# A change to a kernel

A Trainium2 kernel in Tile. Each change is traced through the code before it is run; then its result is given, and at the end why.

## The inputs

From the reference program:

~~~python
D_MODEL = 2048
BATCH = 1
SEQ = 256
DEPTH = 1
N_FOX_HEADS = 8
FOX_HEAD_DIM = D_MODEL // 16
FOX_WIDTH = N_FOX_HEADS * FOX_HEAD_DIM
N_MLSTM_HEADS = 4
MLSTM_V_DIM = D_MODEL // 8
MLSTM_QK_DIM = MLSTM_V_DIM // 2
MLSTM_WIDTH = N_MLSTM_HEADS * MLSTM_V_DIM
MLSTM_QK_WIDTH = N_MLSTM_HEADS * MLSTM_QK_DIM
MIX_WIDTH = FOX_WIDTH + MLSTM_WIDTH
CONV_WIDTH = 4
D_FF = ((8 * D_MODEL // 3 + 255) // 256) * 256
Q_BLOCK = 128
MLSTM_CHUNK = 64
N_ADA = 9
ALPHA = (2 * DEPTH) ** 0.25
BETA = (8 * DEPTH) ** -0.25
LN_EPS = 1e-5
COL_FOX_Q = 0
COL_FOX_K = COL_FOX_Q + FOX_WIDTH
COL_FOX_V = COL_FOX_K + FOX_WIDTH
COL_FOX_F = COL_FOX_V + FOX_WIDTH
COL_MLSTM_Q = COL_FOX_F + N_FOX_HEADS
COL_MLSTM_K = COL_MLSTM_Q + MLSTM_QK_WIDTH
COL_MLSTM_V = COL_MLSTM_K + MLSTM_QK_WIDTH
COL_MLSTM_I = COL_MLSTM_V + MLSTM_WIDTH
COL_MLSTM_F = COL_MLSTM_I + N_MLSTM_HEADS
COL_MLSTM_O = COL_MLSTM_F + N_MLSTM_HEADS
IN_WIDTH = COL_MLSTM_O + MLSTM_WIDTH
_drawn_inputs = setup_inputs
def setup_inputs(seed: int = 0) -> dict:
    key = jax.random.key(seed)
    ks = jax.random.split(key, 24)
    f32 = jnp.float32
    def nrm(k, shape, s):
        return jax.random.normal(k, shape, f32) * s
    D = D_MODEL
    return {
        'x': nrm(ks[0], (BATCH, SEQ, D), 1.0),
        'c': nrm(ks[1], (BATCH, D), 1.0),
        'w_ada': nrm(ks[2], (DEPTH, D, N_ADA * D), 0.1 * D ** -0.5),
        'b_ada': nrm(ks[3], (DEPTH, N_ADA * D), 0.01),
        'ffn1_w_in': nrm(ks[4], (DEPTH, D, 2 * D_FF), D ** -0.5),
        'ffn1_w_out': nrm(ks[5], (DEPTH, D_FF, D), BETA * D_FF ** -0.5),
        'ln1_g': 1.0 + nrm(ks[6], (DEPTH, D), 0.05),
        'ln1_b': nrm(ks[7], (DEPTH, D), 0.02),
        'w_in': nrm(ks[8], (DEPTH, D, IN_WIDTH), D ** -0.5),
        'fox_f_bias': jnp.linspace(1.0, 6.0, N_FOX_HEADS, dtype=f32)[None, :] + nrm(ks[9], (DEPTH, N_FOX_HEADS), 0.1),
        'mlstm_conv_w': nrm(ks[10], (DEPTH, CONV_WIDTH, 2 * MLSTM_QK_WIDTH), CONV_WIDTH ** -0.5),
        'mlstm_conv_b': nrm(ks[11], (DEPTH, 2 * MLSTM_QK_WIDTH), 0.02),
        'mlstm_i_bias': nrm(ks[12], (DEPTH, N_MLSTM_HEADS), 0.1),
        'mlstm_f_bias': jnp.linspace(3.0, 6.0, N_MLSTM_HEADS, dtype=f32)[None, :] + nrm(ks[13], (DEPTH, N_MLSTM_HEADS), 0.1),
        'mlstm_norm_g': 1.0 + nrm(ks[14], (DEPTH, MLSTM_WIDTH), 0.05),
        'w_out': nrm(ks[15], (DEPTH, MIX_WIDTH, D), BETA * MIX_WIDTH ** -0.5),
        'ln2_g': 1.0 + nrm(ks[16], (DEPTH, D), 0.05),
        'ln2_b': nrm(ks[17], (DEPTH, D), 0.02),
        'ffn2_w_in': nrm(ks[18], (DEPTH, D, 2 * D_FF), D ** -0.5),
        'ffn2_w_out': nrm(ks[19], (DEPTH, D_FF, D), BETA * D_FF ** -0.5),
        'ln3_g': 1.0 + nrm(ks[20], (DEPTH, D), 0.05),
        'ln3_b': nrm(ks[21], (DEPTH, D), 0.02),
    }
def setup_inputs(seed=0):
    import zlib
    import numpy as np
    out = dict(_drawn_inputs(seed))
    spreads = {}
    factors = {'b_ada': 5.098,
     'mlstm_conv_b': 7.331,
     'mlstm_i_bias': 200.0,
     'mlstm_norm_g': 6.076,
     'ln2_b': 2.802,
     'ln3_b': 2.772}
    for name, (base, spread) in spreads.items():
        noise = np.random.default_rng([zlib.crc32(name.encode()), seed]).standard_normal(out[name].shape)
        drawn = base * np.exp(spread * noise) if base else spread * noise
        out[name] = __import__('jax').numpy.asarray(drawn.astype(out[name].dtype))
    for name, factor in factors.items():
        out[name] = (out[name] * factor).astype(out[name].dtype)
    return out
~~~

## The kernel

This version passes the check below. Parts that the changes do not touch are left out, as marked.

~~~python
from contextlib import ExitStack, contextmanager
import concourse.bass as bass
import concourse.tile as tile
from concourse import mybir
from concourse._compat import with_exitstack
F32 = mybir.dt.float32
F32R = mybir.dt.float32r
AF = mybir.ActivationFunctionType
ALU = mybir.AluOpType
AX = mybir.AxisListType
PSUM = bass.MemoryType.PSUM
P = 128
T = 256
D = 2048
KD = D // P
DFF = 5632
KF = DFF // P
ALPHA = 2.0 ** 0.25
EPS = 1e-5
NFH = 8
NMH = 4
MV = 256
C_FQ, C_FK, C_FV = 0, 1024, 2048
C_MQ, C_MK, C_MV, C_MO = 3080, 3592, 4104, 5136
QK_SCALE = 128.0 ** -0.5
NEG = -1.0e30
# ... lines 27 to 34 left out
):
    nc = tc.nc
    V, S, G_, PE, SP = nc.vector, nc.scalar, nc.gpsimd, nc.tensor, nc.sync
    cst = ctx.enter_context(tc.tile_pool(name="cst", bufs=1))
    wp = ctx.enter_context(tc.tile_pool(name="wp", bufs=1))
    def gap(pool, nbytes, name):
        pool.tile([P, nbytes // 4], F32, tag=name, name=name)
    wp.tile([P, 4, 520], F32, tag="raw", bufs=3, name="raw_place")
    gap(wp, 320, "gap_hi")
    wp.tile([P, 1024], F32R, tag="hi", bufs=6, name="hi_place")
    wp.tile([P, 10], F32, tag="sums", bufs=4, name="sums_place")
    wp.tile([P, 2, 3], F32, tag="nm", bufs=4, name="nm_place")
    wp.tile([P, 1024], F32R, tag="lo", bufs=6, name="lo_place")
    ap = ctx.enter_context(tc.tile_pool(name="ap", bufs=1))
    sm = ctx.enter_context(tc.tile_pool(name="sm", bufs=2))
    pm = ctx.enter_context(tc.tile_pool(name="pm", bufs=5, space=PSUM))
    pa = ctx.enter_context(tc.tile_pool(name="pa", bufs=3, space=PSUM))
    def mm_tile(name):
        return pm.tile([P, 512], F32, tag="mm", name=name)
    def aux_tile(name):
        return pa.tile([P, 512], F32, tag="aux", name=name)
    ident = cst.tile([P, P], F32, name="ident")
# ... lines 57 to 59 left out
    tri = ap.tile([P, 2 * P], F32, tag="ahi", name="tri")
# ... lines 61 to 63 left out
    trir = cst.tile([P, 2 * P], F32R, name="trir")
# ... lines 65 to 67 left out
    crow = ap.tile([KD, P], F32, tag="alo", name="crow")
    SP.dma_start(crow, c[0].rearrange("(k p) -> k p", p=P))
    res = cst.tile([P, 2, D], F32, name="res")
    for a in range(2):
        SP.dma_start(res[:, a, :], x[0, a * P:(a + 1) * P, :])
    csil = cst.tile([P, KD], F32, name="csil")
# ... lines 74 to 76 left out
    bcol = cst.tile([P, 9, KD], F32, name="bcol")
    mhalf = cst.tile([P, 8], F32, name="mhalf")
    G_.memset(mhalf, -0.5)
    def load_bcol():
        brow = ap.tile([72, 2, P], F32, tag="ahi", name="brow")
        SP.dma_start(brow, b_ada[0].rearrange("(h r p) -> r h p", h=2, p=P))
        bps = aux_tile("bps")
        for i in range(2):
            PE.transpose(bps[:, i * 72:(i + 1) * 72], brow[:, i, :], ident[:72, :72])
        V.tensor_copy(bcol.rearrange("p v k -> p (v k)"), bps[:, :144])
        for v in (1, 4, 7):
            V.tensor_scalar_add(bcol[:, v, :], bcol[:, v, :], 1.0)
    gbias = cst.tile([P, 16], F32, name="gbias")
    hcol = cst.tile([P, 8, 6], F32, name="hcol")
    def load_mixer_smalls():
        hrow = ap.tile([6, 1024], F32, tag="acc", name="hrow")
# ... lines 93 to 106 left out
    def pinned():
        with ExitStack() as s:
            for i in pin.values():
                s.enter_context(tc.issue_after(i))
            yield
    def split(src, hi, lo):
        S.copy(hi, src)
        return V.tensor_tensor(out=lo, in0=src, in1=hi.bitcast(F32), op=ALU.subtract)
    scsh = cst.tile([P, 9, KD], F32, name="scsh")
    gate = cst.tile([P, D], F32, name="gate")
    def pair_cols(v, j):
        return w_ada[0, :, v * D:(v + 2) * D].rearrange("k (v n) -> k v n", v=2)[:, :, j * 512:(j + 1) * 512]
    def ada_acc(acc, raw, k):
        if k == 0:
            V.tensor_scalar_mul(acc, raw, csil[:, k:k + 1])
        else:
            V.scalar_tensor_tensor(out=acc, in0=raw, scalar=csil[:, k:k + 1], in1=acc,
                                   op0=ALU.mult, op1=ALU.add)
    def ada_split(acc, tag):
        ahi = ap.tile([P, 512], F32R, tag="ahi", name=f"ahi{tag}")
        alo = ap.tile([P, 512], F32R, tag="alo", name=f"alo{tag}")
        split(acc, ahi, alo)
        return ahi, alo
    def ada_sum(parts, tag):
        bc = aux_tile(f"bc{tag}")
        for i in range(2):
            PE.matmul(bc, onesr, parts[i], start=i == 0, stop=i == 1)
        return bc
    def ada_pair(v, js):
        for j in js:
            src = pair_cols(v, j)
            acc = ap.tile([P, 2, 512], F32, tag="acc", name=f"acc{v}_{j}")
            for k in range(KD):
                raw = ap.tile([P, 2, 512], F32, tag="araw", bufs=2, name=f"ar{v}_{j}_{k}")
# ... lines 141 to 143 left out
            for i in range(2):
# ... lines 145 to 148 left out
                dg = ap.tile([P, 4, P], F32, tag="alo", name=f"dg{v}_{j}_{i}")
# ... lines 150 to 154 left out
    def ada_gate(v, s):
        for j in range(2):
            c0 = v * D + j * 1024
            acc = ap.tile([P, 1024], F32, tag="acc", name=f"acc{v}_{j}")
            for k in range(KD):
                raw = ap.tile([P, 1024], F32, tag="araw", bufs=2, name=f"ar{v}_{j}_{k}")
# ... lines 161 to 175 left out
    PAUSE = 1
    def ada_queue(*parts):
        def gen():
            for p in parts:
                yield from p
                parts_done[0] += 1
                yield PAUSE
        ada_left["g"] = gen()
    parts_done = [0]
    owed = [0]
    def pump(n):
        owed[0] += n
        while owed[0] >= 1:
            with pinned():
                got = next(ada_left["g"], 0)
            if got is PAUSE:
                break
            owed[0] -= 1
    def need(n):
        while parts_done[0] < n and next(ada_left["g"], 0) != 0:
            owed[0] = 0
    def rsqrt(dst, vv):
        n = vv.shape[-1]
        gap(sm, n * 4, f"rq{n}")
        G_.tensor_tensor(out=dst, in0=vv, in1=mhalf[:, :n], op=ALU.pow)
    def together(*gens):
        gens = list(gens)
        while gens:
            gens = [g for g in gens if next(g, 0) is None]
    def row_std(mv, rs, st):
        V.bn_aggr(mv, st)
        yield
        V.tensor_scalar_add(mv[:, 1:2], mv[:, 1:2], EPS)
        yield
        rsqrt(rs, mv[:, 1:2])
        yield
    def small(n, tag, name):
        return (wp if tag == "sums" else sm).tile([P, n], F32, tag=tag, bufs=4, name=name)
    def stat_tile(tag):
        return sm.tile([P, 4, 6], F32, tag="st", bufs=6, name=f"st_{tag}")
    seq = [0]
    def ntag():
        seq[0] += 1
        return str(seq[0])
    def modulate_both(v, j, rs, xT):
        xf = npool.tile([P, 4, T], F32, tag="xf", name=f"xf{ntag()}")
# ... lines 222 to 242 left out
    def modulate_tile(v, a, k0, nk, rs, xT, xs=None, on_v=False):
        ts_ = slice(a * P, (a + 1) * P)
        n = npool.tile([P, nk * P], F32, tag="n", bufs=2, name=f"n_{ntag()}")
# ... lines 246 to 255 left out
        xf = npool.tile([P, nk, P], F32, tag="xf" if xs is None else "xe", bufs=2 if xs is None else 6,
# ... lines 257 to 268 left out
        hi, lo = (x[:, k0:k0 + nk, ts_] for x in xT)
        S.copy(hi, xf)
        yield
        yield V.tensor_tensor(out=lo, in0=xf, in1=hi.bitcast(F32), op=ALU.subtract)
    def new_xT(tag):
        return (xp.tile([P, KD, T], F32R, name=f"xhi_{tag}"), xp.tile([P, KD, T], F32R, name=f"xlo_{tag}"))
    def load_w(src, nk, w, name, by_parts=False, behind=None, into=None):
        raw = wp.tile([P, nk, w], F32, tag="raw", bufs=3, name=f"raw_{name}")
# ... lines 277 to 280 left out
        for q in range(nk // h):
# ... lines 282 to 293 left out
            hi = wp.tile([P, h, w], F32R, tag="hi", bufs=6, name=f"hi_{name}{q}")
            lo = wp.tile([P, h, w], F32R, tag="lo", bufs=6, name=f"lo_{name}{q}")
# ... lines 296 to 301 left out
    def mm3(o, ah, al, bh, bl, start, stop):
        PE.matmul(o, ah, bh, start=start, stop=False)
        PE.matmul(o, ah, bl, start=False, stop=False)
        PE.matmul(o, al, bh, start=False, stop=stop)
    def cols_form_a(src, c0, outs, xT, name, npump, halves=(0, 1)):
        xhi, xlo = xT
        for kh in halves:
            for k8, hi, lo in load_w(src[kh * 1024:(kh + 1) * 1024, c0:c0 + 256], 8, 256, f"{name}_{kh}"):
                k = kh * 8 + k8
                for f in range(2):
                    fs = slice(f * P, (f + 1) * P)
                    mm3(outs[f], hi[:, fs], lo[:, fs], xhi[:, k, :], xlo[:, k, :],
                        k == 8 * halves[0], k == 8 * halves[-1] + 7)
            npump()
    def ffn_in(w, xT, hT, j0, tag, npump):
        for j in range(j0, DFF // 256):
            ps = [mm_tile(f"gu_{tag}{j}_{f}") for f in range(2)]
            for gu in range(2):
                last = gu and j == DFF // 256 - 1
                cols_form_a(w, gu * DFF + j * 256, [p[:, gu * T:(gu + 1) * T] for p in ps], xT,
                            f"{tag}i{j}_{gu}", (lambda: None) if last else npump)
            for f in range(2):
                sg = sm.tile([P, T], F32, tag="sg", bufs=2, name=f"sg_{tag}{j}_{f}")
                S.activation(sg, ps[f][:, :T], AF.Silu)
                pin["h"] = V.tensor_tensor(out=hT[:, 2 * j + f, :], in0=sg, in1=ps[f][:, T:], op=ALU.mult).ins
        for _ in range(2):
            npump()
    def out_proj(w, rows, nk, tag, npump, finish, before=None, turned=False, spare=None):
        st = [stat_tile(f"{tag}{a}") for a in range(2)]
        nheld = 4 if spare else 3
        col = 0
        late = []
        def catch_up(n):
            while n and late:
                if next(late[0], 0) == 0:
                    late.pop(0)
                else:
                    n -= 1
        for width in (1024, 512, 512):
            nb, kn = width // 512, 2048 // width
            nu = nk // kn
            us = list(range(nu))
            if turned:
                us = us[nu // 2:] + us[nu // 4:nu // 2] + us[:nu // 4]
            ps = {(a, b): mm_tile(f"o_{tag}{col}{a}{b}") for b in range(nb) for a in range(2)}
            lastg = col + width == D
            held = []
            def products(a, args):
                ts_ = slice(a * P, (a + 1) * P)
                for k, hh, hl, hi, lo in args:
                    for b in range(nb):
                        mm3(ps[a, b], hh[:, ts_], hl[:, ts_], hi[:, b * 512:(b + 1) * 512],
                            lo[:, b * 512:(b + 1) * 512], k == us[0] * kn, k == us[-1] * kn + kn - 1)
            def add_up(a, ps=ps, col=col, bs=range(nb)):
                for b in bs:
                    cs = slice(col + b * 512, col + (b + 1) * 512)
                    r = res[:, a, cs]
                    V.tensor_tensor(out=ps[a, b], in0=ps[a, b], in1=gate[:, cs], op=ALU.mult)
                    yield
                    V.scalar_tensor_tensor(out=r, in0=r, scalar=ALPHA, in1=ps[a, b],
                                           op0=ALU.mult, op1=ALU.add)
                    yield
                    V.bn_stats(st[a][:, col // 512 + b, :], r)
                    yield
# ... lines 366 to 389 left out
            if lastg:
                catch_up(99)
                finish(lambda a: products(a, held), add_up, st)
            else:
                col += width
    def ln_params(g, b, tag):
        lg = lnp.tile([P, D], F32, tag="lg", name=f"lg_{tag}")
        lb = lnp.tile([P, D], F32, tag="lb", name=f"lb_{tag}")
        SP.dma_start(lg, g.to_broadcast([P, D]))
        SP.dma_start(lb, b.to_broadcast([P, D]))
        return lg, lb
# ... lines 401 to 440 left out
    def boundary(add_up, st, lgb, v, tag, xT, entry, nk, raws):
# ... lines 442 to 446 left out
        def w_hi():
            k = len(ws)
            hi = wp.tile([P, 1024], F32R, tag="hi", bufs=6, name=f"hi_{tag}e{k}")
            S.copy(hi, raws[k // 2][:, k % 2, :])
            ws.append((k, hi, wp.tile([P, 1024], F32R, tag="lo", bufs=6, name=f"lo_{tag}e{k}")))
        def w_lo(k):
            V.tensor_tensor(out=ws[k][2], in0=raws[k // 2][:, k % 2, :], in1=ws[k][1].bitcast(F32), op=ALU.subtract)
# ... lines 454 to 526 left out
            def first(a, j):
                r = res[:, a, j * 1024:(j + 1) * 1024]
                V.scalar_tensor_tensor(out=r, in0=r, scalar=mv[a][:, 0:1], in1=lgb[0][:, j * 1024:(j + 1) * 1024],
                                       op0=ALU.subtract, op1=ALU.mult)
            def second(a, c0, c1):
                r = res[:, a, c0:c1]
                V.scalar_tensor_tensor(out=r, in0=r, scalar=rs[a], in1=lgb[1][:, c0:c1], op0=ALU.mult, op1=ALU.add)
                SP.dma_start(out[0, a * P:(a + 1) * P, c0:c1], r)
# ... lines 535 to 547 left out
        def split_products(a, k, hi, lo, start, stop):
            ts_ = slice(a * P, (a + 1) * P)
            for b in range(2):
                bs = slice(b * 512, (b + 1) * 512)
                mm3(ps[a, b], xT[0][:, k, ts_], xT[1][:, k, ts_], hi[:, bs], lo[:, bs], start, stop)
# ... lines 553 to 566 left out
    def entry_of(load, got, u0, u1):
        for u in range(u0, u1):
            got[u] = []
            for item in load(u):
                got[u].append(item)
                yield
    R_F, R_IN, R_OUT, R_MX, R_A, R_B = 1.25, 1.2, 1, 1.42, 1.05, .6
    NP = 2
    right = dict(side="right")
    def at(rate):
        return lambda: pump(rate)
    NE = 24
    class Rows:
        def __init__(self, early, late):
            self.parts = early, late
        def __getitem__(self, key):
            p, f, t = key
            a, b = (f.start, f.stop) if isinstance(f, slice) else (f, f + 1)
            assert b <= NE or a >= NE
            r = self.parts[a >= NE][p, a % NE if a < NE else a - NE:b if b <= NE else b - NE, t]
            return r if isinstance(f, slice) else r[:, 0, :]
    hp = tc.alloc_tile_pool(name="hp1", bufs=1)
    h_late = hp.tile([P, KF - NE, T], F32, name="hT1b")
    h0 = [hp.tile([P, 2, T], F32R, name=f"h0_{i}") for i in range(2)]
    hp_early = tc.alloc_tile_pool(name="hp1e", bufs=1)
    hT = Rows(hp_early.tile([P, NE, T], F32, name="hT1a"), h_late)
    ep = tc.alloc_tile_pool(name="ep1", bufs=1)
    xp = tc.alloc_tile_pool(name="xp1", bufs=1, **right)
    npool = tc.alloc_tile_pool(name="np1", bufs=1, **right)
    xT = new_xT("f1")
    W1 = ffn1_w_in[0]
    def first_columns(j, acc, mb, ws, shifts=None):
        cps = aux_tile(f"cp{j}"), mm_tile(f"cq{j}")
        def column(q):
            cp = cps[q % 2][:, q:q + 2]
            qs = slice(q * P, (q + 1) * P)
            for v in range(2):
                if shifts is None:
                    PE.matmul(cp[:, v:v + 1], acc[:, v, qs], ones[:, 0:1], start=True, stop=True)
                elif v:
                    PE.matmul(cp[:, 1:2], acc[:, qs], ones[:, 0:1], start=True, stop=True)
                else:
                    PE.matmul(cp[:, 0:1], shifts[:, qs], ones[0:1, 0:1], start=True, stop=True)
            k = 4 * j + q
            V.tensor_tensor(out=scsh[:, 0:2, k:k + 1], in0=cp.unsqueeze(2), in1=bcol[:, 0:2, k:k + 1], op=ALU.add)
# ... lines 612 to 623 left out
    def first_ada0(ws):
        src = pair_cols(0, 0)
        acc = gate[:, :512]
        part = mm_tile("row0")
        shifts = ap.tile([P, 2, 512], F32, tag="acc", name="shifts")[0:1, 0, :]
        spots = [hT[:, 4 * i:4 * i + 4, :].rearrange("p f t -> p (f t)") for i in range(KF // 4)] + [gate[:, 1024:]]
        spots = [r.rearrange("p (v n) -> p v n", v=2) for r in spots]
        for k in range(KD):
            if k in (12, 13):
                raw = ap.tile([P, 2, 512], F32, tag="araw", bufs=2, name=f"ar0_0_{k}")
            elif k == 14:
                next(ws)
                raw = ep.tile([P, 2, 512], F32, tag="aw", name=f"ar0_0_{k}")
# ... lines 637 to 654 left out
    def first_ada(j):
        src = pair_cols(0, j)
        if j % 2:
            acc = ap.tile([P, 2, 512], F32, tag="acc", name=f"acc0_{j}")
        else:
            acc = gate[:, :1024].rearrange("p (v n) -> p v n", v=2)
        for k in range(KD):
            where, tag, n = (ep, "aw", 1) if k % 3 == 2 else (ap, "araw", 2)
            raw = where.tile([P, 2, 512], F32, tag=tag, bufs=n, name=f"ar0_{j}_{k}")
# ... lines 664 to 677 left out
    NS = 12
    def first_part(f0, f1):
        if f0 < KF:
            return hT[:, f0:f1, :]
        return gate[:, 1024 + (f0 - KF) * T:1024 + (f1 - KF) * T].rearrange("p (f t) -> p f t", t=T)
    def first_w(j, i):
        c0 = (i % 2) * DFF + i // 2 * 512
        for k, hi, lo in load_w(W1[j * 512:(j + 1) * 512, c0:c0 + 512], 4, 512, f"s{j}_{i}",
                                not i + j):
            yield 4 * j + k, hi, lo
    def first_in(j, i, ws):
# ... lines 689 to 697 left out
        for b, ps in enumerate(pss):
# ... lines 699 to 704 left out
            if j == 3 and gu:
                for f in range(f0, f0 + 2):
                    sg = sm.tile([P, T], F32, tag="sg", bufs=2, name=f"sgs{f}")
# ... lines 708 to 710 left out
    def ws_halves():
        it = first_w(0, 0)
        for _ in range(2):
            ws.extend(next(it) for _ in range(2))
            yield
# ... lines 716 to 739 left out
                    s.enter_context(tc.issue_after(x_cast[0]))
                    s.enter_context(tc.issue_after(pin["x"]))
                first_in(j, i, ws if i + j == 0 else first_w(j, i))
            for _ in range((2, 1, 2, 1, 2, 2, 1, 2, 1, 2, 1, 0)[i] if j < 3 else i not in (4, 9, 11)):
                with pinned():
                    next(fa, 0)
            if j == 3 and i > 2:
                pump(R_F)
    npool.release()
    ep.release()
    ffn_in(W1, xT, hT, NS, "f1", at(R_IN))
    xp.release()
    lnp = tc.alloc_tile_pool(name="ln1", bufs=1, **right)
    lgb = ln_params(ln1_g, ln1_b, "1")
    for t in ("hhi", "hlo"):
        lnp.tile([P, 2, T], F32R, tag=t, bufs=6, name=f"{t}_place")
    gap(lnp, 320, "gap_h")
    need(1)
    W = w_in[0]
    def mo_raw(u):
        raw = wp.tile([P, 2, 1024], F32, tag="raw", bufs=3, name=f"raw_mo{u}")
        SP.dma_start(raw, W[u * 256:(u + 1) * 256, C_MO:C_MO + 1024].rearrange("(k p) n -> p k n", p=P))
        return raw
    def mo_load(u):
        for k, hi, lo in load_w(W[u * 256:(u + 1) * 256, C_MO:C_MO + 1024], 2, 1024, f"mo_{u}", u == 3):
            yield 2 * u + k, hi, lo
    ent = {}
    def finish1(products, add_up, st):
        need(2)
        products(0)
        products(1)
        ent["dead"].release()
        hp.release()
        ent["xp"] = tc.alloc_tile_pool(name="xp2", bufs=1)
        gap(ent["xp"], 544, "gap_x")
        ent["np"] = tc.alloc_tile_pool(name="np2", bufs=1)
        ent["f"] = (add_up, st)
    def h_rows(k):
        if first:
            hhi, hlo = first.pop()
        else:
            hhi = lnp.tile([P, 2, T], F32R, tag="hhi", bufs=6, name=f"hh{ntag()}")
            hlo = lnp.tile([P, 2, T], F32R, tag="hlo", bufs=6, name=f"hl{ntag()}")
        split(hT[:, k:k + 2, :], hhi, hlo)
        return [(hhi[:, q, :], hlo[:, q, :]) for q in range(2)]
    first = [h0]
    def dead_rows():
        hp_early.release()
        ent["dead"] = dp = tc.alloc_tile_pool(name="dead", bufs=1)
        his, los = ([dp.tile([P, 2, 512], F32R, name=f"d{x}{q}") for q in range(2)] for x in ("hi", "lo"))
        for i in range(2):
            first.append([dp.tile([P, 2, T], F32R, name=f"d{x}{i}") for x in ("hh", "hl")])
        return [(his[q], [los[q]]) for q in range(2)]
    out_proj(ffn1_w_out[0], h_rows, KF, "f1", at(R_OUT), finish1, spare=dead_rows)
    xp, npool = ent["xp"], ent["np"]
    xT = new_xT("mx")
    raws = [mo_raw(u) for u in range(3)]
    mow = {}
    fence, _, xs, ws = boundary(*ent["f"], lgb, 3, "1", xT, entry_of(mo_load, mow, 3, 6), KD, raws)
    lnp.release()
    def sigmoid_table():
        q = sm.tile([P, 1], F32, tag="rq1", name="rq_table")
        tc.keep_in_program_order(S.activation(q, mhalf[:, :1], AF.Sigmoid))
    mps = {(a, b): mm_tile(f"mo{a}{b}") for a in range(2) for b in range(2)}
    with tc.issue_after(fence.ins):
        cols_1024(raws, xs, ws, mow, mo_load, mps, xT, at(R_MX), 0, 8, sigmoid_table)
    npool.release()
    xhi, xlo = xT
    mx = tc.alloc_tile_pool(name="mx", bufs=1, **right)
    yF = mx.tile([P, NFH, T], F32, tag="yF", name="yF")
    def m_tile(name, dt=F32):
        return mx.tile([P, 2, MV + 2], dt, tag="m", bufs=9, name=name)
    yM = [m_tile(f"yM{h}") for h in range(NMH)]
    og = [m_tile(f"og{h}") for h in range(NMH)]
    mask2 = mx.tile([P, 2 * P], F32, name="mask2")
    G_.memset(mask2, 0.0)
    G_.affine_select(out=mask2[:, P:], in_=mask2[:, P:], compare_op=ALU.is_ge, fill=NEG, base=0,
                     pattern=[[-1, P]], channel_multiplier=1)
    side = []
    done = set()
    def advance(n):
        for g in list(side):
            if n == 0:
                break
            got = next(g, 0)
            if got == 0:
                side.remove(g)
            n -= got is not True
    def until(names):
        while not done.issuperset(names):
            advance(NP)
    def step():
        pump(R_MX)
        advance(NP)
    def wait(names):
        while not done.issuperset(names):
            yield True
    emptied = [None]
    def cols_form_b(c0, col, ws, use, name):
        ps = {(a, b): mm_tile(f"b_{name}{col}{a}{b}") for b in range(len(ws)) for a in range(2)}
        cb = [sum(ws[:b]) for b in range(len(ws) + 1)]
        for u in range(4):
            for k4, hi, lo in load_w(W[u * 512:(u + 1) * 512, c0 + col:c0 + col + cb[-1]], 4, cb[-1],
                                     f"{name}{col}_{u}", behind=emptied[0] if u else None):
                k = u * 4 + k4
                for a in range(2):
                    ts_ = slice(a * P, (a + 1) * P)
                    for b in range(len(ws)):
                        bs = slice(cb[b], cb[b + 1])
                        mm3(ps[a, b][:, :ws[b]], xhi[:, k, ts_], xlo[:, k, ts_], hi[:, bs], lo[:, bs],
                            k == 0, k == KD - 1)
            step()
        for b in range(len(ws)):
            for a in range(2):
                emptied[0] = use(col + cb[b], a, ps[a, b], ws[b]).ins
    def log_sigmoid(dst, src):
        ab = sm.tile([P, 2, 12], F32, tag="ab", bufs=1, name="ab")
        V.scalar_tensor_tensor(out=ab, in0=src, scalar=-1.0, in1=src, op0=ALU.mult, op1=ALU.max)
        S.activation(ab, ab, AF.Exp, scale=-1.0)
        S.activation(ab, ab, AF.Ln, bias=1.0)
        V.tensor_scalar_min(dst, src, 0.0)
        V.tensor_tensor(out=dst, in0=dst, in1=ab, op=ALU.subtract)
    def cumsum_col(dst, lf, n, tag):
        ps = aux_tile(f"cc_{tag}")
        PE.matmul(ps[:, 0:n], triu1[:, :P], lf[:, 0, :], start=True, stop=True)
        PE.matmul(ps[:, n:2 * n], ones, lf[:, 0, :], start=True, stop=False)
        PE.matmul(ps[:, n:2 * n], triu1[:, :P], lf[:, 1, :], start=False, stop=True)
        V.tensor_copy(dst, ps[:, :2 * n].rearrange("p (a n) -> p a n", a=2))
    def form_a_four(c0, name, before_last=lambda: None):
        ps = [mm_tile(f"pr_{name}{i}") for i in range(2)]
        for u in range(4):
            if u == 3:
                before_last()
            for k4, hi, lo in load_w(W[u * 512:(u + 1) * 512, c0:c0 + 512], 4, 512, f"{name}{u}"):
                k = 4 * u + k4
                for f in range(4):
                    fs = slice(f * P, (f + 1) * P)
                    mm3(ps[f // 2][:, f % 2 * T:(f % 2 + 1) * T], hi[:, fs], lo[:, fs], xhi[:, k, :], xlo[:, k, :],
                        k + f % 2 == 0, k + f % 2 == KD)
            step()
        return [ps[f // 2][:, f % 2 * T:(f % 2 + 1) * T] for f in range(4)]
    gz = mx.tile([P, 2, 16], F32, name="gz")
    def use_fv(col, a, ps, w):
        wv = min(w, 1024 - col)
        out_ = S.copy(yF[:, col // P:(col + wv) // P, a * P:(a + 1) * P],
                      ps[:, :wv].rearrange("p (h n) -> p h n", n=P))
        if wv < w:
            out_ = S.copy(gz[:, a, 0:8], ps[:, wv:w])
            V.tensor_tensor(out=gz[:, a, 0:8], in0=gz[:, a, 0:8], in1=gbias[:, 0:8], op=ALU.add)
        return out_
    lg = mx.tile([P, 2, 12], F32, name="lg")
    ccol = mx.tile([P, 2, 12], F32, name="ccol")
    fcol, mcol = ccol[:, :, 0:8], ccol[:, :, 8:12]
    LO = 32
    nfrow = mx.tile([P, T], F32R, name="nfrow")
    ng = mx.tile([P, T], F32R, name="ng")
    lg2 = mx.tile([P, 2, LO + 8], F32, name="lg2")
    acol = mx.tile([P, 2, LO + 4], F32, name="acol")
    for t in (nfrow.bitcast(F32), ng.bitcast(F32), lg2, acol):
        G_.memset(t, 0.0)
    rowsel = mx.tile([P, 8], F32R, name="rowsel")
    V.tensor_tensor(out=rowsel, in0=ident[:, :8], in1=ident[:, LO:LO + 8], op=ALU.add)
    def sel(h):
        return rowsel[:, h:h + 1].to_broadcast([P, P])
    def fox_head(qs, h):
        yield from wait(["gates"])
        lps = aux_tile(f"lps{h}")
        s = mx.tile([P, 3 * P], F32, tag="s", bufs=2, name=f"s{h}")
        nm = wp.tile([P, 2, 3], F32, tag="nm", bufs=4, name=f"nm{h}")
        for qt in range(2):
            cs = slice(qt * P, P + qt * T)
            nk = P * (qt + 1)
            PE.matmul(lps[:, cs], qs[:, 0, qt * P:(qt + 1) * P], qs[:, 1, :nk], start=True, stop=False)
            PE.matmul(lps[:, cs], sel(h), nfrow[:, :nk], start=False, stop=True)
        cols = [slice(0, P), slice(P, 3 * P)]
        with tc.manual_schedule(engines={mybir.EngineType.DVE}):
            for qt, cs in enumerate(cols):
                V.scalar_tensor_tensor(out=s[:, cs], in0=lps[:, cs], scalar=fcol[:, qt, h:h + 1],
                                       in1=mask2[:, T - P * (qt + 1):], op0=ALU.add, op1=ALU.add)
            for qt, cs in enumerate(cols):
                V.tensor_reduce(out=nm[:, qt, 0:1], in_=s[:, cs], axis=AX.X, op=ALU.max, negate=True)
        for qt, cs in enumerate(cols):
            S.activation(s[:, cs], s[:, cs], AF.Exp, bias=nm[:, qt, 0:1], accum_out=nm[:, qt, 1:2])
        for qt, cs in enumerate(cols):
            V.reciprocal(nm[:, qt, 2:3], nm[:, qt, 1:2])
            S.mul(s[:, cs], s[:, cs], nm[:, qt, 2:3])
        done.add(f"qs{h}")
        yield
        tps = aux_tile(f"ptp{h}")
        for i in range(3):
            PE.transpose(tps[:, i * P:(i + 1) * P], s[:, i * P:(i + 1) * P], ident)
        if h in (2, 3):
            pT = mx.tile([P, 2, T + 4], F32, tag="u", bufs=2, name=f"pT{h}").rearrange("p a t -> p (a t)")
        else:
            pT = mx.tile([P, 3 * P], F32, tag="pT", bufs=2, name=f"pT{h}")
        S.copy(pT[:, :3 * P], tps[:, :3 * P])
        yield
        if h < 4:
            yield from wait(["fv0"])
        yps = aux_tile(f"yps{h}")
        PE.matmul(yps[:, :T], yF[:, h, :P], pT[:, :T], start=True, stop=False)
        PE.matmul(yps[:, P:T], yF[:, h, P:], pT[:, T:3 * P], start=False, stop=True)
        S.copy(yF[:, h, :], yps[:, :T])
        done.add(f"row{h}")
        yield
    for h in range(NMH):
        V.memset(yM[h][:, :, MV:], 1.0)
    def use_mv(col, a, ps, w):
        wv = min(w, 1024 - col)
        for i in range(0, wv, MV):
            out_ = S.copy(yM[(col + i) // MV][:, a, :MV], ps[:, i:i + MV])
        if wv < w:
            S.copy(gz[:, a, 12:16], ps[:, wv:wv + 4])
            out_ = S.copy(gz[:, a, 8:12], ps[:, wv + 4:w])
            V.tensor_tensor(out=gz[:, a, 8:12], in0=gz[:, a, 8:12], in1=gbias[:, 12:16], op=ALU.add)
            V.tensor_tensor(out=gz[:, a, 12:16], in0=gz[:, a, 12:16], in1=gbias[:, 8:12], op=ALU.add)
        return out_
    nacol = mx.tile([P, 2, 4], F32, name="nacol")
    em = mx.tile([P, 2, 4], F32, name="em")
    gp = [mx.tile([LO + 4, P + T], F32, name=f"gp{i}") for i in range(2)]
    def gates():
        log_sigmoid(lg, gz[:, :, 0:12])
        yield
        cumsum_col(ccol, lg, 12, "g")
        for i in (0, LO):
            V.tensor_copy(lg2[:, :, i:i + 8], lg[:, :, 0:8])
        ps = aux_tile("frow")
        PE.matmul(ps[:LO + 8, :T], lg2[:, 0, :], triu1, start=True, stop=False)
        PE.matmul(ps[:LO + 8, P:T], lg2[:, 1, :], triu1[:, :P], start=False, stop=True)
        S.mul(nfrow[:LO + 8], ps[:LO + 8, :T], -1.0)
        low = nfrow[LO:LO + 8]
        V.scalar_tensor_tensor(out=low, in0=ps[LO:LO + 8, :T], scalar=-1.0, in1=low.bitcast(F32),
                               op0=ALU.mult, op1=ALU.subtract)
        for i in (0, LO):
            V.tensor_tensor(out=acol[:, :, i:i + 4], in0=gz[:, :, 12:16], in1=mcol, op=ALU.subtract)
        V.tensor_scalar_mul(nacol, acol[:, :, 0:4], -1.0)
        yield
        aps = aux_tile("aps")
        for a in range(2):
            PE.transpose(aps[:LO + 4, a * P:(a + 1) * P], acol[:, a, :], ident)
        for i in range(2):
            V.memset(gp[i][:, :P], 0.0)
        V.tensor_scalar_max(gp[0][:, P:], aps[:LO + 4, :T], 0.0)
        for i in range(8):
            sh = 1 << i
            V.tensor_tensor(out=gp[(i + 1) % 2][:, P:], in0=gp[i % 2][:, P:],
                            in1=gp[i % 2][:, P - sh:P + T - sh], op=ALU.max)
        S.copy(ng[:LO + 4], gp[0][:, P:])
        low = ng[LO:LO + 4]
        V.tensor_tensor(out=low, in0=gp[0][LO:, P:], in1=low.bitcast(F32), op=ALU.subtract)
        for _ in range(4):
            yield
        gps = aux_tile("gps")
        for a in range(2):
            PE.transpose(gps[:, a * 4:(a + 1) * 4], gp[0][:4, P + a * P:P + (a + 1) * P], ident[:4, :4])
        V.tensor_tensor(out=em, in0=mcol, in1=gps[:, :8].rearrange("p (a n) -> p a n", a=2), op=ALU.add)
        S.activation(em, em, AF.Exp, scale=-1.0)
        done.add("gates")
        yield
    def conv_part(us, os_, i):
        for h, o in enumerate(os_):
            hc = hcol[:, 4 * i + h, :]
            u, y = us[h // 2][:, h % 2, :], o[:, i, :]
            S.activation(y, u[:, 4:4 + T], AF.Identity, bias=hc[:, 4:5], scale=hc[:, 3:4])
            for jj in range(3):
                V.scalar_tensor_tensor(out=y, in0=u[:, 1 + jj:1 + jj + T], scalar=hc[:, jj:jj + 1], in1=y,
                                       op0=ALU.mult, op1=ALU.add)
            if h % 2:
                yield
        for o in os_:
            S.activation(o[:, i, :], o[:, i, :], AF.Silu)
            if i:
                S.mul(o[:, 1, :], o[:, 1, :], QK_SCALE)
        if i:
            q = sm.tile([P, 1], F32, tag="rq1", name="rq_exp")
            S.activation(q, os_[3][:, 1, 0:1], AF.Exp, scale=0.0)
        done.add(f"conv{i}")
        yield
    ss = mx.tile([P, 2, NMH], F32, name="ss")
    def hm(h):
        return yM[h][:, :, :MV]
    def mlstm_head(o, h):
        yield from wait(["gates", "conv1"])
        qm, km = o[:, 0, :], o[:, 1, :]
        gb = aux_tile(f"gb{h}")
        sps = [aux_tile(f"sps{h}")[:, :T], gb[:, T:T + P]]
        dm = mx.tile([P, T + P], F32, tag="dm", bufs=2, name=f"dm{h}")
        PE.matmul(gb[:, :T], sel(h), ng, start=True, stop=True)
        for i in range(2):
            PE.matmul(sps[i], km[:, i * P:(i + 1) * P], qm[:, i * P:], start=True, stop=True)
        for i in range(2):
            d = dm[:, i * T:T + i * P]
            S.activation(d, gb[:, i * P:T], AF.Relu, bias=nacol[:, i, h:h + 1])
            S.activation(d, d, AF.Exp, scale=-1.0)
            V.tensor_tensor(out=d[:, :P], in0=d[:, :P], in1=triu1[:, :P], op=ALU.mult)
            V.tensor_tensor(out=d, in0=sps[i], in1=d, op=ALU.mult)
        done.add(f"o{h}")
        yield
        yield True
        nps = [aux_tile(f"nps{h}{tt}") for tt in range(2)]
        for tt in range(2):
            PE.matmul(nps[tt][:, :MV + 1], dm[:, tt * P:(tt + 1) * P], yM[h][:, 0, :MV + 1],
                      start=True, stop=tt == 0)
        PE.matmul(nps[1][:, :MV + 1], dm[:, T:], yM[h][:, 1, :MV + 1], start=False, stop=True)
        for tt in range(2):
            dn = sm.tile([P, 2], F32, tag="dn", bufs=4, name=f"dn{h}{tt}")
            V.scalar_tensor_tensor(out=dn[:, 0:1], in0=nps[tt][:, MV:MV + 1], scalar=-1.0, in1=em[:, tt, h:h + 1],
                                   op0=ALU.mult, op1=ALU.max)
            V.tensor_tensor(out=dn[:, 0:1], in0=nps[tt][:, MV:MV + 1], in1=dn[:, 0:1], op=ALU.max)
            V.reciprocal(dn[:, 1:2], dn[:, 0:1])
            S.mul(hm(h)[:, tt, :], nps[tt][:, :MV], dn[:, 1:2])
            S.activation(nps[tt][:, :MV], hm(h)[:, tt, :], AF.Square, accum_out=ss[:, tt, h:h + 1])
        done.add(f"head{h}")
        yield
    rr = mx.tile([P, 8], F32, name="rr")
    def mlstm_rms():
        yield from wait([f"head{h}" for h in range(NMH)])
        V.tensor_scalar(out=ss, in0=ss, scalar1=1.0 / MV, scalar2=EPS, op0=ALU.mult, op1=ALU.add)
        rsqrt(rr, ss.rearrange("p a n -> p (a n)"))
        done.add("rms")
        yield
    m_parts = {}
    def mlstm_out(h):
        yield from wait(["rms"])
        for tt in range(2):
            o = og[h][:, tt, :MV]
            V.scalar_tensor_tensor(out=o, in0=hm(h)[:, tt, :], scalar=rr[:, tt * 4 + h:tt * 4 + h + 1],
                                   in1=o, op0=ALU.mult, op1=ALU.mult)
        yield
        yp = aux_tile(f"ytp{h}")
        for tt in range(2):
            for b in range(2):
                PE.transpose(yp[:, b * T + tt * P:b * T + (tt + 1) * P],
                             og[h][:, tt, b * P:(b + 1) * P], ident)
        his, los = (m_tile(f"y{i}_{h}", F32R) for i in "hl")
        for b in range(2):
            hi, lo = m_parts[h, b] = his[:, b, :MV], los[:, b, :MV]
            y, g = yp[:, b * T:(b + 1) * T], hcol[:, 2 * h + b, 5:6]
            S.activation(hi, y, AF.Copy, scale=g)
            V.scalar_tensor_tensor(out=lo, in0=y, scalar=g, in1=hi.bitcast(F32), op0=ALU.mult, op1=ALU.subtract)
            done.add(f"row{8 + 2 * h + b}")
        yield
    for a in range(2):
        for h in range(NMH):
            emptied[0] = S.activation(og[h][:, a, :MV], mps[a, h // 2][:, h % 2 * MV:(h % 2 + 1) * MV],
                                      AF.Sigmoid).ins
    cols_form_b(C_FV, 512, [256, 264], use_fv, "fv")
    cols_form_b(C_MV, 512, [256, 264], use_mv, "mv")
    side.append(gates())
    cols_form_b(C_MV, 0, [512], use_mv, "mv")
    def new_qk(name, before):
        until(before)
        return mx.tile([P, 2, T], F32, tag="qk", bufs=4, name=name)
    def fox_heads(h0, name, before):
        qs = {}
        def queries():
            for h in range(h0, h0 + 4):
                qs[h] = new_qk(f"qs{h}", before(h))
                S.mul(qs[h][:, 0, :], psq[h - h0], QK_SCALE)
        psq = form_a_four(C_FQ + h0 * P, f"f{name}")
        psk = form_a_four(C_FK + h0 * P, f"f{name}k", queries)
        for h in range(h0, h0 + 4):
            S.copy(qs[h][:, 1, :], psk[h - h0])
            side.append(fox_head(qs[h], h))
    fox_heads(4, "b", lambda h: ())
    for i, c0 in enumerate((C_MQ, C_MK)):
        ps = form_a_four(c0, f"m{i}")
        if i:
            until(["conv0"])
        us = [mx.tile([P, 2, T + 4], F32, tag="u", bufs=2, name=f"u_{i}_{h}") for h in range(2)]
        for u in us:
            V.memset(u[:, :, 0:4], 0.0)
        for h in range(NMH):
            S.copy(us[h // 2][:, h % 2, 4:], ps[h])
        if i == 0:
            os_ = [new_qk(f"o_{h}", [f"qs{h + 4}"]) for h in range(NMH)]
        side.append(conv_part(us, os_, i))
    side += [mlstm_head(o, h) for h, o in enumerate(os_)]
    side.append(mlstm_rms())
    side += [mlstm_out(h) for h in range(NMH)]
    fox_heads(0, "a", lambda h: [f"o{h}"])
    cols_form_b(C_FV, 0, [512], use_fv, "fv")
    done.add("fv0")
    xp.release()
    lnp = tc.alloc_tile_pool(name="ln2", bufs=1)
    lgb = ln_params(ln2_g, ln2_b, "2")
    def before(k):
        until([f"row{i}" for i in (k, k + 1)])
        if k == 2:
            need(4)
    gap(lnp, 224, "gap_y")
    yhi, ylo = (lnp.tile([P, NFH, T], F32R, name=f"y{i}") for i in ("hi", "lo"))
    def y_rows(k):
        if k >= 8:
            return [m_parts[(k - 8) // 2, b] for b in range(2)]
        hi, lo = yhi[:, k:k + 2, :], ylo[:, k:k + 2, :]
        if f"parts{k}" not in done:
            split(yF[:, k:k + 2, :], hi, lo)
            done.add(f"parts{k}")
        return [(hi[:, q, :], lo[:, q, :]) for q in range(2)]
    W2 = ffn2_w_in[0]
    def gu_raw(u):
        raw = wp.tile([P, 2, 2, 512], F32, tag="raw", bufs=3, name=f"raw_gu{u}")
        src = W2[u * 256:(u + 1) * 256, :].rearrange("k (g n) -> k g n", g=2)[:, :, :512]
        for k in range(2):
            SP.dma_start(raw[:, k], src[k * P:(k + 1) * P])
        return raw.rearrange("p k g n -> p k (g n)")
    def gu_load(u):
        raw = gu_raw(u)
        for k in range(2):
            hi = wp.tile([P, 1024], F32R, tag="hi", bufs=6, name=f"hi_gu{u}{k}")
            lo = wp.tile([P, 1024], F32R, tag="lo", bufs=6, name=f"lo_gu{u}{k}")
            for b in range(2):
                bs = slice(b * 512, (b + 1) * 512)
                split(raw[:, k, bs], hi[:, bs], lo[:, bs])
            yield 2 * u + k, hi, lo
    def finish2(products, add_up, st):
        products(0)
        products(1)
        mx.release()
        ent["xp"] = tc.alloc_tile_pool(name="xp3", bufs=1, **right)
        ent["np"] = tc.alloc_tile_pool(name="np3", bufs=1, **right)
        ent["f"] = (add_up, st)
    def dead_heads():
        hi = mx.tile([P, 2, 2, 512], F32R, tag="yF", name="yw")
        lo = [mx.tile([P, 1, 512], F32R, tag="qk", bufs=4, name=f"yw{k}") for k in range(4)]
        return [(hi[:, q], lo[2 * q:2 * q + 2]) for q in range(2)]
    out_proj(w_out[0], y_rows, KD, "mx", step, finish2, before, True, dead_heads)
    xp, npool = ent["xp"], ent["np"]
    xT = new_xT("f2")
    raws = [gu_raw(u) for u in range(3)]
    guw = {}
    fence, mr2, xs, ws = boundary(*ent["f"], lgb, 6, "2", xT, entry_of(gu_load, guw, 3, 4), 8, raws)
    lnp.release()
    gups = {(a, g): mm_tile(f"ge{g}{a}") for a in range(2) for g in range(2)}
    with tc.issue_after(fence.ins):
        cols_1024(raws, xs, ws, guw, gu_load, gups, xT, at(R_A), 0, 4)
    npool.release()
    hp = tc.alloc_tile_pool(name="hp2", bufs=1)
    hT = hp.tile([P, KF, T], F32, name="hT2")
    first.append([hp.tile([P, 2, T], F32R, name=f"h1_{i}") for i in range(2)])
    npool = tc.alloc_tile_pool(name="np4", bufs=1, **right)
    def part(a, g):
        i = 36 + 4 * a + 2 * g
        return hT[:, i:i + 2, :].rearrange("p f t -> p (f t)")
    for a in range(2):
        for g in range(2):
            S.copy(part(a, g), gups[a, g])
    def half_in(j, kh, tag):
        ps = [mm_tile(f"{tag}{j}_{f}") for f in range(2)]
        for gu in range(2):
            cols_form_a(W2, gu * DFF + j * 256, [p[:, gu * T:(gu + 1) * T] for p in ps], xT,
                        f"{tag}{j}_{gu}", at(R_B if kh else R_A), (kh,))
        return ps
    def late_features(i, n):
        need(n)
        mb = modulate_both(6, i, mr2, xT)
        next(mb)
        return mb
    for j in range(2, 10):
        if j == 8:
            for _ in mb:
                pass
        if j == 7:
            mb = late_features(2, 5)
        ps = half_in(j, 0, "fh")
        for f in range(2):
            i = 2 * j + f
            S.copy(hT[:, i, :], ps[f][:, :T])
            S.copy(hT[:, i + 16, :], ps[f][:, T:])
    mb = late_features(3, 6)
    gups = {(a, g): mm_tile(f"gf{g}{a}") for a in range(2) for g in range(2)}
    cols_1024([], {}, [], {}, gu_load, gups, xT, at(R_B), 4, 8, lambda: [None for _ in mb])
    for a in range(2):
        for g in range(2):
            V.tensor_tensor(out=part(a, g), in0=part(a, g), in1=gups[a, g], op=ALU.add)
        S.activation(part(a, 0), part(a, 0), AF.Silu)
        V.tensor_tensor(out=part(a, 0), in0=part(a, 0), in1=part(a, 1), op=ALU.mult)
    for j in range(2, 10):
        ps = half_in(j, 1, "fs")
        if j == 2:
            for a in range(2):
                tp = aux_tile(f"tpe{a}")
                for q in range(4):
                    PE.transpose(tp[:, q * P:(q + 1) * P], part(a, 0)[:, q * P:(q + 1) * P], ident)
                S.copy(hT[:, 0:4, a * P:(a + 1) * P], tp.rearrange("p (k t) -> p k t", k=4))
        for f in range(2):
            i = 2 * j + f
            g, u = hT[:, i, :], hT[:, i + 16, :]
            V.tensor_tensor(out=g, in0=g, in1=ps[f][:, :T], op=ALU.add)
            V.tensor_tensor(out=u, in0=u, in1=ps[f][:, T:], op=ALU.add)
            sg = sm.tile([P, T], F32, tag="sg", bufs=2, name=f"sgf{i}")
            S.activation(sg, g, AF.Silu)
            V.tensor_tensor(out=g, in0=sg, in1=u, op=ALU.mult)
    npool.release()
    ffn_in(W2, xT, hT, 10, "f2", at(R_B))
    need(7)
    xp.release()
    lnp = tc.alloc_tile_pool(name="ln3", bufs=1, **right)
    lgb = ln_params(ln3_g, ln3_b, "3")
    for t in ("hhi", "hlo"):
        lnp.tile([P, 2, T], F32R, tag=t, bufs=6, name=f"{t}_place")
    gap(lnp, 320, "gap_h")
    def finish3(products, add_up, st):
        to_out(products, add_up, st, lgb)
    out_proj(ffn2_w_out[0], h_rows, KF, "f2", at(R_B), finish3)
    hp.release()
    lnp.release()
_INS = ['x', 'c', 'w_ada', 'b_ada', 'ffn1_w_in', 'ffn1_w_out', 'ln1_g', 'ln1_b', 'w_in', 'fox_f_bias',
        'mlstm_conv_w', 'mlstm_conv_b', 'mlstm_i_bias', 'mlstm_f_bias', 'mlstm_norm_g', 'w_out',
        'ln2_g', 'ln2_b', 'ffn2_w_in', 'ffn2_w_out', 'ln3_g', 'ln3_b']
_OUTS = [((1, 256, 2048), 'float32')]
def kernel(**inputs):
    import numpy as _np
    import concourse.bacc as _bacc
    import concourse.tile as _tile
    from concourse import mybir as _mybir
    from concourse.bass_utils import run_bass_kernel_spmd as _run
    nc = _bacc.Bacc("TRN2", target_bir_lowering=False, num_devices=1)
    arrays, args = {}, []
    for name in _INS:
        a = _np.ascontiguousarray(inputs[name])
        arrays[f"in_{name}_dram"] = a
        args.append(nc.dram_tensor(f"in_{name}_dram", a.shape, _mybir.dt.from_np(a.dtype), kind="ExternalInput").ap())
    for i, (shape, dtype) in enumerate(_OUTS):
        dt = _mybir.dt.from_np(_np.dtype(dtype))
        args.append(nc.dram_tensor(f"out_{i}_dram", shape, dt, kind="ExternalOutput").ap())
    with _tile.TileContext(nc) as tc:
        layer_kernel(tc, *args)
    r = _run(nc, [arrays], core_ids=[0])
    return r.results[0]["out_0_dram"]
~~~

## The check

Each version is built for the chip and then run in the instruction-level simulator with its race detector on. The run must end, and the outputs must be finite and agree with the reference within bounds. A version can fail by a data race, a semaphore race, a deadlock, NaN or inf, wrong values, a read of memory that it has not written, or a refusal by the build. The simulator fills memory that was never written with NaN and refuses most reads of bytes that still belong to an earlier tile. Tile gives a tile its slot at its first write; tiles of one tag take their slots in the order in which the code first writes them, while other ready work may be reordered; a deadlock over slots is found when the kernel is built.

## Change 1, to the kernel above

~~~diff
--- before.py
+++ after.py
@@ -1101,7 +1101,6 @@
         for h in range(h0, h0 + 4):
             S.copy(qs[h][:, 1, :], psk[h - h0])
             side.append(fox_head(qs[h], h))
-    fox_heads(4, "b", lambda h: ())
     for i, c0 in enumerate((C_MQ, C_MK)):
         ps = form_a_four(c0, f"m{i}")
         if i:
@@ -1112,12 +1111,14 @@
         for h in range(NMH):
             S.copy(us[h // 2][:, h % 2, 4:], ps[h])
         if i == 0:
-            os_ = [new_qk(f"o_{h}", [f"qs{h + 4}"]) for h in range(NMH)]
+            os_ = [new_qk(f"o_{h}", ()) for h in range(NMH)]
         side.append(conv_part(us, os_, i))
     side += [mlstm_head(o, h) for h, o in enumerate(os_)]
     side.append(mlstm_rms())
     side += [mlstm_out(h) for h in range(NMH)]
-    fox_heads(0, "a", lambda h: [f"o{h}"])
+    NP = 3
+    fox_heads(4, "b", lambda h: [f"o{h - 4}"])
+    fox_heads(0, "a", lambda h: [f"qs{h + 4}"])
     cols_form_b(C_FV, 0, [512], use_fv, "fv")
     done.add("fv0")
     xp.release()
~~~

### Trace

1. The diff, in order.
 - Hunk 1 removes `fox_heads(4, "b", lambda h: ())` from before the conv loop.
 - Hunk 2: `os_` now uses `new_qk(f"o_{h}", ())`, tag "qk", bufs=4.
 - Hunk 2 also sets `NP = 3`, read by `step` and `until`.
 - `fox_heads(4, "b", ...)` returns after the mlstm generators are queued and waits on `o0..o3`. `fox_heads(0, "a", ...)` waits on `qs4..qs7`. Generator order changes the use of "qk", "dm", "s", "pT", "u" and PSUM tag "aux" (`bufs=3`).

2. Names. `until(())` ends at once, as `done.issuperset(())` is true. `before(4)` gives `o0`, added by `mlstm_head`; `before(0)` gives `qs4`, added by `fox_head`. Every name that `until` awaits has a producer already in `side`. `NP` is a variable of the enclosing function, so the closures see 3.

3. "qk" slots. `o_0..o_3` take the four slots, first written in `conv_part` 0. `qs4` needs `o_0` free; its last readers are the `sps` matmuls, traced before `done.add("o0")`. `qs0` needs `qs4` free; its readers are the `lps` matmuls, traced before `done.add("qs4")`. This chain closes.

4. Does three at a time break "s" (2 slots)? Suppose heads 4, 5, 6 run their first part in one call. The `s6` write waits for the transposes of `s4`. Those need `tps4` in "aux", after `lps4, lps5, lps6`; `lps4` is free once the DVE has read it. No return path to `s6` exists. Likewise `pT6` waits for `yps4`, which finds a slot freed by `tps4`. This closes.

5. State at `NP = 3`. `gates` yields 7 times and ends on its 8th `next`: 4 calls in `cols_form_b(C_MV, 0, ...)`, 4 in `form_a_four` "m0". `conv0` yields 3 times and ends on the 4th call in "m1". So `side = [conv1, m0, m1, m2, m3, rms, out0..out3]`.

6. The calls of `advance(3)` in the first `form_a_four` of `fox_heads(4)`:
 - Call 1: conv1 first yield; the rest return True, costing nothing.
 - Call 2: conv1 second yield.
 - Call 3: conv1 adds "conv1" (n=2); m0 passes its wait and traces its first part (n=1); m1 likewise (n=0). Tiles: gb0, sps0, dm0, gb1, sps1, dm1.
 - Call 4: conv1 ends (n=2); m0 and m1 return `yield True`, uncounted; m2 traces its first part (n=1), m3 too (n=0). Tiles: gb2, sps2, dm2, gb3, sps3, dm3.
 - Call 5, in the key product: m0 first reaches `nps = [aux_tile(...) ...]`.

7. Can `dm2` get its slot? `dm` has `bufs=2`, held by dm0 and dm1. dm0 is last read by `PE.matmul(nps[1][:, :MV + 1], dm[:, T:], ...)` of head 0, dm1 by head 1's. Both come after call 4 in the code.

8. Can those `nps` matmuls be moved ahead? The "aux" order is gb2, sps2, gb3, sps3, then nps00. gb2 stays held at least until `S.activation(d, gb[:, i * P:T], AF.Relu, ...)` has written dm2. sps2 stays held until `V.tensor_tensor(out=d, in0=sps[i], ...)`, also into dm2. gb3 stays held at least until the same activation writes dm3. That is all three slots, so sps3 has none and cannot be first written; nps00 must follow sps3. Extra aux tiles from `pump` (bodies partly left out) could only lengthen the queue.
 The cycle is dm2 → release of dm0 or dm1 → nps matmuls → sps3's turn → release of gb2, sps2 or gb3 → dm2 or dm3. Reordering ready work cannot open it.

9. Did the old arrangement meet this too? With NP=2 and the fox heads 4..7 already run down, conv1's last part and m0 share a call. Next come conv1's end and m1. Then m0's nps is traced (n=1), m1 gives True, and m2 follows (n=0). dm0's readers precede dm2 in the code, so it never queues four heads. A leftover fox generator would only spend budget ahead of them. The new budget of 3 admits m0 and m1 together, and the free `yield True` then lets m2 and m3 in.

10. Remaining places. "u": `pT2` and `pT3` follow conv1's readers. "m": order within `mlstm_out` is unchanged. `fv0`: pT0 and pT1 hold "pT" and pT2, pT3 hold "u" until the last `cols_form_b`, with heads 4..7 earlier in `side`; no fault there.

11. Weighing. Names, "qk", "s" and "pT" hold. The cycle over "dm" and "aux" follows from printed lines and is certain on every schedule; it is met while slots are assigned at build, before anything runs. The forecast is a deadlock.

Verdict before the run: it deadlocks (chance of passing: 5 in 100).

### Result

The version deadlocked.

~~~text
DeadlockException: Deadlock detected!
Tile sps3_10459 (needed by I-10462, InstMatmult from kernel.py::1029) is waiting for a slot of tag 'aux' of pool 'pa' (bufs=3); all of that tag's slots are held by gb2_10444, gb3_10458, sps2_10445.
Tile dm2_10446 (needed by I-10450, InstActivation from kernel.py::1032) is waiting for a slot of tag 'dm' of pool 'mx' (bufs=2); all of that tag's slots are held by dm0_10332, dm1_10346.
Tile qs7_10737 (needed by I-10738, InstActivation from kernel.py::1098) is waiting for a slot of tag 'qk' of pool 'mx' (bufs=4); all of that tag's slots are held by o_3_9835, qs4_10731, qs5_10733, qs6_10735.
Tile ahi5_0_1_11094 (needed by I-11096, InstTensorCopy from kernel.py::113) is waiting for a slot of tag 'ahi' of pool 'ap' (bufs=1); all of that tag's slots are held by ahi5_0_0_10945.
Tile ar5_1_2_11290 (needed by I-11291, InstDMACopy from kernel.py::161) is waiting for a slot of tag 'araw' of pool 'ap' (bufs=2); all of that tag's slots are held by ar5_1_0_11284, ar5_1_1_11287.
Tile acc5_1_11283 (needed by I-11286, InstTensorScalarPtr from kernel.py::121) is waiting for a slot of tag 'acc' of pool 'ap' (bufs=1); all of that tag's slots are held by acc5_0_10416.
Tile pr_fak1_11150 (needed by I-11163, InstMatmult from kernel.py::303) is waiting for a slot of tag 'mm' of pool 'pm' (bufs=5); all of that tag's slots are held by pr_fa0_10806, pr_fa1_10807, pr_fak0_11149, pr_fb1_10112, pr_fbk1_10473.
Tile hi_fak30_11434 (needed by I-11436, InstTensorCopy from kernel.py::113) is waiting for a slot of tag 'hi' of pool 'wp' (bufs=6); all of that tag's slots are held by hi_fak00_11153, hi_fak01_11181, hi_fak10_11223, hi_fak11_11251, hi_fak20_11335, hi_fak21_11363.
Tile raw_fv0_2_11641 (needed by I-11642, InstDMACopy from kernel.py::279) is waiting for a slot of tag 'raw' of pool 'wp' (bufs=3); all of that tag's slots are held by raw_fak3_11432, raw_fv0_0_11508, raw_fv0_1_11589.
[cut]
~~~

## Trying a fix

Steps 6 to 8 found this: `dm2` waits on `dm0` and `dm1` (`bufs=2`), while `sps3` waits on `gb2`, `sps2` and `gb3` (`bufs=3`). Head h must not start before head h - 2 has traced its `nps` matmuls; waiting on its `head` name adds no space.

~~~diff
--- before.py
+++ after.py
@@ -1020,5 +1020,5 @@
         return yM[h][:, :, :MV]
     def mlstm_head(o, h):
-        yield from wait(["gates", "conv1"])
+        yield from wait(["gates", "conv1"] + ([f"head{h - 2}"] if h > 1 else []))
         qm, km = o[:, 0, :], o[:, 1, :]
         gb = aux_tile(f"gb{h}")
~~~

Call 5 now traces the `nps` work of heads 0 and 1 before the first part of head 2, and call 6 starts head 3. Every reader of `dm0` and `dm1` then precedes `dm2` and `dm3`, and `aux` drains in order. The names `head0` and `head1` need nothing later, so `until` ends. No tile grows. The risk left is a second fault in the fox heads' new order or in left-out lines, but "s", "pT", "u" and "qk" close when recounted. Chance of passing: 83 in 100.

The patched version passed the check.

The run confirms that the names close and that no second fault shows; the patched version was not run on a chip. The patch cures the cycle. In the printed cycle `gb3` holds the third "aux" slot and `sps3` waits for one, both queued before head 0's `nps` tiles. Two more "dm" slots would open the cycle too, but the space for them is untested. Given up are the starts of heads 2 and 3 in call 4. `NP = 3` and the new order stay.

## Why change 1 failed

The check's text decides the case: Tile gives a slot at the first write, and tiles of one tag are first written in code order. A later `nps` tile therefore cannot overtake an `aux` tile that has no slot, even though the `nps` matmuls would free what the queue waits for. Before the change, `NP = 2` put the `nps` matmuls of head 0 before `dm2`, and those of head 1 before `dm3`.

On a chip. The build stops while the instructions are being ordered, so no program exists and nothing reaches a chip.

The trace in hindsight. Step 6 decided it: its call-by-call replay, with the uncounted `yield True`, holds on a recount, and steps 7 and 8 predicted the printed holders.

The failing build left steps 4 and 10 open for "s" and "pT". The patched version passed with those lines untouched, so the orders hold under its schedule. Step 8 mentioned extra "aux" tiles from `pump`, whose bodies are partly left out, but the cycle does not depend on them.

To carry over. When a change raises a per-call budget or reorders generators that share slots, replay each call with its uncounted yields. Check that the readers which free a tag's slots are traced before enough later tiles to fill both that tag and the one those readers need.
